# A change to a kernel

A Trainium2 kernel in raw Bass. Each change is traced through the code before it is run; then its result is given, and at the end why.

## The inputs

From the reference program:

~~~python
D_MODEL = 1024
BATCH = 1
SEQ = 512
DEPTH = 1
MIX_W = D_MODEL
HEAD_DIM = 64
ATTN_W = MIX_W // 2
N_ATTN_HEADS = ATTN_W // HEAD_DIM
N_KV_HEADS = 2
KV_W = N_KV_HEADS * HEAD_DIM
WINDOW = 128
BLOCK = 128
RET_W = MIX_W - ATTN_W
N_RET_HEADS = 4
RET_HEAD_DIM = RET_W // N_RET_HEADS
RET_CHUNK = 128
IN_W = ATTN_W + 2 * KV_W + 4 * RET_W
D_FF = 2816
CONV_WIDTH = 3
RMS_EPS = 1e-6
GN_EPS = 1e-6
MASK_VALUE = -1e30
DA_HEADS = 8
DA_V_DIM = 2 * HEAD_DIM
NSA_HEADS = 16
NSA_GROUPS = 2
NSA_HPG = NSA_HEADS // NSA_GROUPS
CMP_BLOCK = 32
CMP_STRIDE = 16
CMP_HIDDEN = 256
SLC_BLOCK = 64
SLC_TOPN = 16
WIN = 512
Q_BLOCK = 128
SLC_Q_BLOCK = 64
ROPE_THETA = 10000.0
EPS = 1e-6
NEG_INF = -1e30
FORCE_SCORE = 1e9
DA_QK_W = DA_HEADS * 2 * HEAD_DIM
DA_V_W = DA_HEADS * DA_V_DIM
NSA_Q_W = NSA_HEADS * HEAD_DIM
NSA_KV_W = NSA_GROUPS * HEAD_DIM
NSA_GATE_W = 3 * NSA_HEADS
IN_WIDTHS = (DA_QK_W, DA_QK_W, DA_V_W, NSA_Q_W) + (NSA_KV_W,) * 6 + (NSA_GATE_W, D_MODEL, D_MODEL)
def setup_inputs(seed=0):
    out = dict(first_inputs(seed))
    for name, value in second_inputs(seed + 1).items():
        if name != "x":
            out[name + "_2"] = value
    return out
def setup_inputs(seed=0):
    import zlib
    import numpy as np
    out = dict(_drawn_inputs(seed))
    spreads = {}
    factors = {'mix_post_norm': 3.039,
     'ffn_pre_norm': 3.095,
     'conv_b': 5.607,
     'ffn_post_norm': 4.585,
     'ffn1_norm_2': 4.334,
     'mix_norm_2': 2.907,
     'da_head_norm_2': 16.144,
     'cmp_pos_2': 7.091,
     'ffn2_norm_2': 4.927}
    for name, (base, spread) in spreads.items():
        noise = np.random.default_rng([zlib.crc32(name.encode()), seed]).standard_normal(out[name].shape)
        drawn = base * np.exp(spread * noise) if base else spread * noise
        out[name] = __import__('jax').numpy.asarray(drawn.astype(out[name].dtype))
    for name, factor in factors.items():
        out[name] = (out[name] * factor).astype(out[name].dtype)
    return out
~~~

## The kernel

This version passes the check below. Parts that the changes do not touch are left out, as marked.

~~~python
from contextlib import ExitStack
import numpy as np
import concourse.bass as bass
from concourse import mybir
F32 = mybir.dt.float32
F32R = mybir.dt.float32r
BF16 = mybir.dt.bfloat16
ACT = mybir.ActivationFunctionType
ALU = mybir.AluOpType
AX = mybir.AxisListType
P = 128
SEQ = 512
# ... lines 13 to 25 left out
HD = 64
# ... lines 27 to 31 left out
STAGES = [
# ... lines 33 to 53 left out
    ("da", 0, [0] * 8, [16, 16, 16, 16, 16, 16, 32, 0]),
# ... lines 55 to 70 left out
def counts():
    chunk, freed, filled = {}, {}, {}
    c, fr, fi = 0, [0] * 8, [0] * 8
    for name, n, streamed, other in STAGES:
        chunk[name], freed[name], filled[name] = c, list(fr), list(fi)
        c += n
        fr = [a + b + d for a, b, d in zip(fr, streamed, other)]
        fi = [a + b for a, b in zip(fi, other)]
# ... lines 79 to 84 left out
def program(nc, t, out, stop=None):
# ... lines 86 to 88 left out
    def on(name):
        return names.index(name) < last_stage
    n_chunks = N_CHUNKS if stop is None else CHUNK0[stop]
    with ExitStack() as ctx:
        def sb(name, shape, dt=F32):
            return ctx.enter_context(nc.sbuf_tensor(name, shape, dt))
        def sem(name):
            return ctx.enter_context(nc.semaphore(name))
# ... lines 97 to 192 left out
        Kh = at("Kh", 40, [P, 2, 2, SEQ], F32R)
# ... lines 194 to 263 left out
        full = [sem(f"full{b}") for b in range(8)]
        boot = sem("boot")
        boot2 = sem("boot2")
        boot3 = sem("boot3")
        x_ready = sem("x_ready")
        n_sq = sem("n_sq")
        r_sum = sem("r_sum")
        r_std = sem("r_std")
        xn_ready = sem("xn_ready")
        ht_hi = sem("ht_hi")
        roped = sem("roped")
        swapped = [sem(f"swapped{u}") for u in range(2)]
        post_used = sem("post_used")
        r_sq = sem("r_sq")
        l_max = sem("l_max")
        l_prob = sem("l_prob")
        l_hi = sem("l_hi")
        l_low = sem("l_low")
        l_done = sem("l_done")
        ct_hi = sem("ct_hi")
        ct_lo = sem("ct_lo")
        gn_mv = sem("gn_mv")
        gn_sd = sem("gn_sd")
        gn_rs = sem("gn_rs")
        cat_ret = sem("cat_ret")
        staged = sem("staged")
# ... lines 290 to 296 stand in the diff
        at_hi = sem("at_hi")
        qk_hi = sem("qk_hi")
        ks_f = sem("ks_f")
        ks_hi = sem("ks_hi")
        ks_lo = sem("ks_lo")
        vs_hi = sem("vs_hi")
        in_c2 = sem("in_c2")
        hid_v = sem("hid_v")
        kcb_zero = sem("kcb_zero")
        u_ready = sem("u_ready")
        g_ready = sem("g_ready")
        y_ready = sem("y_ready")
        u_max = sem("u_max")
        u_gate = sem("u_gate")
        u_prob = sem("u_prob")
        u_hi = sem("u_hi")
        o_low = sem("o_low")
        ca_hi = sem("ca_hi")
        vc_hi = sem("vc_hi")
        vc_zero = sem("vc_zero")
        yn_hi = sem("yn_hi")
        yn_lo = sem("yn_lo")
        mt_f = sem("mt_f")
        mt_hi = sem("mt_hi")
        mt_lo = sem("mt_lo")
        yd_out = sem("yd_out")
        yd_in = sem("yd_in")
        yd_norm = sem("yd_norm")
        in_cwv = sem("in_cwv")
        g_out = [sem(f"g_out{u}") for u in range(2)]
        g_in = [sem(f"g_in{u}") for u in range(4)]
        g_sig = sem("g_sig")
        y_hi = sem("y_hi")
        y_lo = sem("y_lo")
        da_sq = sem("da_sq")
        da_ss = sem("da_ss")
        da_sd = sem("da_sd")
        da_fin = sem("da_fin")
        cm_a = sem("cm_a")
        cm_s = sem("cm_s")
        cm_e = sem("cm_e")
        cm_p = sem("cm_p")
        f_out = sem("f_out")
        s_out = sem("s_out")
        LOCAL = [(0, 0, 0, 0), (0, 128, 128, 1), (1, 0, 384, 2), (1, 256, 640, 3)]
        TOTAL = 32
        TWIN_AT = {CHUNK0["vda"] + 4: (0,), CHUNK0["vda"] + 7: (1,), CHUNK0["nsf"]: (2, 3), CHUNK0["nsf"] + 1: (4, 5),
                   CHUNK0["nsf"] + 2: (6, 7)}
# ... lines 345 to 357 stand in the diff
            return 8 + t - t // 9 - 1 if t % 9 and t < 27 else None
        GAIN = [gpre0, gpre, gpre, gpre, gpre4]
        BEFORE = {1: ("out1", KT), 2: ("down1", FT), 3: ("down2", FT), 4: ("out2", KT)}
        AFTER = ["qa", "up1", "up2", "rope_dq", "up3"]
        def exists(t):
            return 0 <= t < TOTAL
        def width(t):
            return (t % 4 + 1) * P
        def span(it, scale, const, size):
            return slice(it * scale + const, it * scale + const + size)
        def four(a):
            return a.rearrange("p (k n) -> p k n", k=4)
        def bank_t(tt, half):
            return 2 * tt + half
        SWAP0 = {"rope_r": 0, "rope_dq": 8, "rope_dk": 16, "nsf": 24, "rope_q": 26}
        def swap_parts(n):
            return [(64, 0, 64), (0, 64, 64)] if n < 8 else [(32, 0, 32), (0, 32, 32), (96, 64, 32), (64, 96, 32)]
        def swap_done(n):
            return 16 * sum(len(swap_parts(j)) for j in range(n % 2, n + 1, 2))
        block = ctx.enter_context(nc.Block())
        @block.sync
        def _(sp):
            w = t["w_all"]
# ... lines 381 to 387 stand in the diff
            for n in range(3, SLOTS):
                sp.dma_start(raw[:, n, :], w[n]).then_inc(w_raw[n], 16)
            def swap(stage, c, bank, use, src, dst):
                n = SWAP0[stage] + c
                sp.wait_ge(free[bank], FREED[stage][bank] + use + 1)
                at_least(sp, roped, n - 1)
                for a, b, size in swap_parts(n):
                    sp.dma_start(dst[b:b + size, :], src[a:a + size, :]).then_inc(swapped[n % 2], 16)
            def swaps(m):
                if m == CHUNK0["rope_q"] and on("cmp"):
                    sp.wait_ge(yd_out, 16 * TT)
                    sp.wait_ge(da_sq, 2)
                    sp.dma_start(cw1v[:].rearrange("p j n -> p (j n)"), t["cw1"][1]).then_inc(in_cwv, 16)
                c = m - CHUNK0["rope_r"]
                if 0 <= c < 8 and on("rope_r"):
                    swap("rope_r", c, 6 + c % 2, c // 2, qkr[:, c, :], swp_r[:, c % 2, :])
                for stage, src, tile0, dst in (("rope_dq", qkd, 0, swp_d), ("rope_dk", qkd, 8, swp_d)):
                    c = m - CHUNK0[stage]
                    if 0 <= c < 8 and on(stage):
                        swap(stage, c, c % 4, c // 4, src[:, tile0 + c, :], dst[:, c % 2, :])
                c = m - CHUNK0["rope_q"]
                if 0 <= c < 8:
                    swap("rope_q", c, 6 + c % 2, c // 2, qn(c), qnr(c))
                if m in TWIN_AT and on("da"):
                    for head in TWIN_AT[m]:
                        u = head % 2
                        sp.wait_ge(k_hi, 2 * head + 2)
# ... lines 415 to 421 stand in the diff
                if m == CHUNK0["nst"] + 2 and on("cmp"):
                    sp.wait_ge(da_fin, 1)
                    for tt in range(TT):
                        sp.dma_start(y_dram[tt], YD[:, tt, :]).then_inc(yd_out, 16)
                c = m - CHUNK0["nsa"]
                if 0 <= c < 16:
                    sp.wait_ge(free[7], FREED["nsa"][7] + c + 1)
                    sp.dma_start(g_dram[c], gst[c % 2][:]).then_inc(g_out[c % 2], 16)
            for n in range(SLOTS, n_chunks):
                sp.wait_ge(w_used, n - SLOTS + 1)
                sp.dma_start(raw[:, n % SLOTS, :], w[n]).then_inc(w_raw[n % SLOTS], 16)
                swaps(n - SLOTS)
            if stop is None:
                for tt in range(TT):
                    sp.wait_ge(f_out, tt + 1)
                    sp.dma_start(out[tt * P:(tt + 1) * P, :], XN[:, tt, :]).then_inc(s_out, 16)
                sp.wait_ge(s_out, TT * 16)
            else:
                k = sum(4 for s in ("out1", "down1", "down2", "out2") if on(s))
                sp.wait_ge(x_ready, k)
                sp.dma_start(out.rearrange("(t p) d -> p t d", p=P), X[:]).then_inc(s_out, 16)
                sp.wait_ge(s_out, 16)
        @block.gpsimd
        def _(pl):
            def everywhere(v):
                return v.rearrange("(a n) -> a n", a=1).broadcast_to((P, v.shape[0]))
# ... lines 448 to 483 left out
            if on("da"):
                def qk_low(it, head):
                    u = head % 2
                    k = qkd[:, span(it, 2, 8 + head, 1), :].rearrange("p a n -> p (a n)")
                    if head >= 2:
                        pl.wait_ge(at_hi, 4 * (head - 2) + 3)
                    for m in range(2):
                        own = slice(HD * m, HD * m + HD)
                        pool.drain()
                        pool.tensor_copy(Kh[own, u, m, :], k[own, :])
                        pool.drain().then_inc(k_hi, 1)
                    for m in range(2):
                        own = slice(HD * m, HD * m + HD)
                        pool.drain()
                        pool.tensor_tensor(Kl[own, u, m, :], k[own, :], Kh[own, u, m, :], ALU.subtract).then_inc(st_lo, 1)
                    q = qkd[:, span(it, 2, head, 1), :].rearrange("p a n -> p (a n)")
                    for m in range(2):
                        own, other = slice(HD * m, HD * m + HD), slice(HD * (1 - m), HD * (1 - m) + HD)
                        pool.drain()
                        pl.wait_ge(st_hi, q_parts(head) + m + 1)
                        pool.tensor_tensor(Qst[other, u, m, :], q[own, :], Qst[own, u, m, :], ALU.subtract).then_inc(st_lo, 1)
                def v_low(it, head):
                    u = head % 2
                    pool.drain()
                    pl.wait_ge(st_hi, v_casts(head))
                    by_tile = lambda a: a.rearrange("p (t n) -> p t n", t=TT)
                    pool.tensor_tensor(by_tile(Vst[:, u, 1, :]), vd[:, :, span(it, 2 * P, head * P, P)],
                                       by_tile(Vst[:, u, 0, :]), ALU.subtract).then_inc(st_lo, 1)
                pl.wait_ge(roped, 8 + 16)
                for m in range(2):
                    other = slice(HD * (1 - m), HD * (1 - m) + HD)
                    for u in range(2):
# ... lines 516 to 523 stand in the diff
                v_low(0, 7)
                if on("cmp"):
                    pool.drain()
                    load(posT[:], t["posT"], in_pos)
                    load(cw1k[:].rearrange("p j n -> p (j n)"), t["cw1"][0], in_cw)
                pl.wait_ge(full[6], FILLED["da"][6] + TOTAL)
                load(cos[:], t["c_cos_n"], in_rope)
                load(sin[:], t["c_sin_n"], in_rope)
            if on("cmp"):
                def inputs(kv):
                    pl.wait_ge(free[7], FREED["nsf"][7] + kv + 1)
                    for jp in range(2):
                        for g in range(2):
                            h = slice(64 * g, 64 * g + 64)
                            src = kcv[h, kv, :].rearrange("p (n r a) -> p r n a", r=8, a=2)
                            pool.drain()
                            for part in range(2):
                                x = src[:, :, part:part + N_CMP, jp]
                                pz = posT[h, kv, 16 * part:16 * part + 16].rearrange("p (j a) -> p j a", a=2)[:, :, jp:jp + 1].broadcast_to((64, 8, N_CMP))
                                last = pool.tensor_tensor(cA[64 * jp:64 * jp + 64, kv, 8 * part:8 * part + 8, g * 31:(g + 1) * 31], x, pz, ALU.add)
                    last.then_inc(cm_a, 1)
                pl.wait_ge(in_pos, 16)
                inputs(0)
                load(w2k[:], t["w2k"], in_cw)
                load(w2v[:], t["w2v"], in_cw)
                inputs(1)
            if on("nsa"):
                def queries(h):
                    u = h % 2
                    own, other = slice(HD * u, HD * u + HD), slice(HD * (1 - u), HD * (1 - u) + HD)
                    x = qnr(h // 2)[own, :]
                    pool.drain()
                    pool.tensor_copy(QSn[own, u, :], x)
                    pool.drain()
                    pool.tensor_tensor(QSn[other, u, :], x, QSn[own, u, :], ALU.subtract).then_inc(staged, 1)
# ... lines 559 to 595 left out
        def _(pe):
# ... lines 597 to 698 left out
                    turn_tile(i, 2)
                    gemm_half(then, 0, 0)
                    turn_tile(i, 3)
                    gemm_half(then, 1, 0)
                    gemm_half(then, 2, 0)
                    gemm_half(then, 3, 0)
                for c in range(4):
                    gemm_half(then, c, 1)
            def ht_lhs(c):
                return HTh[:, c, :], HTl[:, c, :]
            def y_lhs(c):
                return Yh[:, c % Y_SLOTS, :], Yl[:, c % Y_SLOTS, :]
            def rope(stage):
                for c in range(4 if stage == "rope_dq" else 0, 8):
                    gemm_f(stage, c, c % 4, 0, 1, c // 4)
            def up(stage):
                for c in range(4, 2 * FT):
                    gemm_f(stage, c, c % 4, 0, 1, c // 4)
            def down(stage):
                i = int(stage[-1]) - 1
                for c in range(FT - TAIL):
                    pe.wait_ge(y_lo, FT * i + c + 1)
                    chunk_t(stage, c, *y_lhs(c), c == 0, False, tiles=(2, 3, 0, 1) if c == 0 else range(TT))
            def scores(t):
                i, u, b2 = t % 4, t // 4 % 2, 2 * (t % 2)
                w = width(t)
# ... lines 725 to 731 stand in the diff
                    dst = ps[b][:, 0:w]
                    tensor.matmul(dst, Qst[:, u, m, q], Kh[:, u, m, 0:w], start=True, stop=False)
                    tensor.matmul(dst, Qst[:, u, m, q], Kl[:, u, m, 0:w], start=False, stop=False)
                    tensor.matmul(ps[b][:, w - P:w], identb[:], causal, start=False, stop=True).then_inc(full[b], 1)
            def turn(t):
                pe.wait_ge(a_ready, t + 1)
                b = 4 + t % 2
                bank_free("da", b, t // 2)
                for j in range(width(t) // P):
                    last = tensor.transpose(ps[b][:, j * P:(j + 1) * P], Pb2[:, t % 2, 0, j * P:(j + 1) * P], ident[:])
                last.then_inc(full[b], 1)
            def values(t):
                u, n = t % 2, t % 4 + 1
                b = 6
                bank_free("da", b, t)
                if t % 4 == 0:
                    pe.wait_ge(st_lo, v_parts(t // 4))
                bank_free("da", 4 + u, t // 2 + 1)
                for j in range(n):
                    a = slice(j * P, (j + 1) * P)
                    last = three(ps[b][:, 0:P], ATdh[:, u, 0, a], ATdl[:, u, 0, a], Vst[:, t // 4 % 2, 0, a], Vst[:, t // 4 % 2, 1, a],
                                 j == 0, j == n - 1)
                last.then_inc(full[b], 1)
            def nsf_steps(a, b):
                for n in range(a, b):
                    c, k = n // 8, n % 8
# ... lines 758 to 812 left out
            if on("local"):
# ... lines 814 to 827 left out
                def local_turn(h):
                    x = PL[:, h % 2, :]
                    def turned(dst, i, own):
                        a = LOCAL[i][2] + (P if own and i else 0)
# ... lines 832 to 959 left out
            if on("da"):
# ... lines 961 to 1032 left out
            if on("nsa"):
# ... lines 1034 to 1079 left out
                        if k == 0:
                            pe.wait_ge(free[3], FREED["nsa"][3] + s + 1)
                        elif k == 1:
                            pe.wait_ge(free[4], FREED["nsa"][4] + s + 1)
                        elif k == 2:
                            pe.wait_ge(free[5], FREED["nsa"][5] + s + 1)
                        w = (4 - k) * P
                        v = vhl[m][:, k, g, :]
                        tensor.matmul(ps[b][:, k * P:], v, AUh[:, o:o + w], start=False, stop=False)
                        last = tensor.matmul(ps[b][:, k * P:], v, AUl[:, o:o + w], start=False, stop=m == 1 and k == 2)
                    if m == 1:
                        last.then_inc(full[b], 1)
                def gate_steps(c, first, end):
                    w = weights(CHUNK0["nsa"] + c)
                    if first == 0:
                        bank_free("nsa", 7, c)
                    for k in range(first, end):
                        a = slice(k * P, (k + 1) * P)
                        last = three(ps[7][:], Wh[:, w, a], Wl[:, w, a], HTh[:, k, :], HTl[:, k, :], k == 0, k == KT - 1)
                    if end == KT:
                        last.then_inc(w_used, 1)
                pe.wait_ge(ks_lo, 1)
                unit_scores(0)
                pe.wait_ge(free[7], FREED["rope_q"][7] + 4)
                cmp_scores(1)
                gate_steps(0, 0, 4)
# ... lines 1106 to 1113 stand in the diff
                        unit_scores(s + 2)
                    gate_steps(*GATE_AT[s])
                    unit_values(s)
            if on("pns"):
                def y_turn(r):
                    if r == 0:
                        pe.wait_ge(yd_norm, TT)
                    for k in range(4 * r, 4 * r + 4):
                        b = 4 + k % 4
                        bank_free("ydat", b, r)
                        for tt in range(TT):
                            last = tensor.transpose(ps[b][:, tt * P:(tt + 1) * P], YD[:, tt, k * P:(k + 1) * P], ident[:])
                        last.then_inc(full[b], 1)
                def project(stage, c, hh, hl, ready=None):
                    w = weights(CHUNK0[stage] + c)
                    bank_free(stage, c % 4, c // 4)
                    for k in range(KT):
                        if ready is not None:
                            ready(k)
                        a = slice(k * P, (k + 1) * P)
                        last = three(ps[c % 4][:], Wh[:, w, a], Wl[:, w, a], hh[:, k, :], hl[:, k, :], k == 0, k == KT - 1)
                    last.then_inc(w_used, 1)
                project("pns", 0, HTh, HTl, lambda k: pe.wait_ge(yn_lo, k + 1))
                for c in range(1, 4):
                    project("pns", c, HTh, HTl)
                y_turn(0)
# ... lines 1140 to 1156 left out
        def _(ac):
# ... lines 1158 to 1288 left out
                    scalar.copy(Yh[:, k % Y_SLOTS, :], Y[:, k, :]).then_inc(y_hi, 1)
                    split(CHUNK0[stage] + c + LEAD)
            def exps(t):
                w = width(t)
                u = t % 2
                for m in range(2):
                    b = 2 * u + m
                    ac.wait_ge(mx_done, 2 * t + m + 1)
                    scalar.activation(Pb2[:, u, m, 0:w], ps[b][:, 0:w], ACT.Exp, bias=nmx[:, u, m:m + 1],
                                      accum_out=rs[:, u, m:m + 1]).then_inc(free[b], 1)
            def high(t):
                w = width(t)
                u = t % 2
                filled("da", 4 + u, t // 2)
                at_least(ac, full[6], FILLED["da"][6] + t - 1)
                scalar.copy(ATdh[:, u, 0, 0:w], ps[4 + u][:, 0:w]).then_inc(at_hi, 1)
            def da_out(t):
                filled("da", 6, t)
                scalar.activation(YD[:, t % 4, span(0, 2 * P, t // 4 * P, P)], ps[6][:, 0:P], ACT.Copy,
                                  scale=rr[:, t % STEPS, 0:1]).then_inc(free[6], 1)
            def nsf_out(c):
                chunk_done("nsf", c)
                if c >= 2:
                    ac.wait_ge(st_lo, qk_parts((4, 7)[c - 2]) + 4)
                dst = kcv[:, c, :] if c < 2 else kraw[:, c - 2, :]
                scalar.copy(dst, ps[7][:]).then_inc(free[7], 1)
            def attention():
# ... lines 1316 to 1322 stand in the diff
                    if exists(t - 2):
                        da_out(t - 2)
                    high(t)
                    head = t // 4 + 2
                    if exists(t + 2):
                        exps(t + 2)
                    if t % 4 == 2 and head < 8:
                        q_high(head, 0)
                    if t % 4 == 3 and head < 8:
                        q_high(head, 1)
                    if t % 4 == 0 and t:
                        v_high(t // 4)
                    if t in HIGH_AT:
                        split(CHUNK0["vda"] + 7 + HIGH_AT.index(t) + LEAD)
                da_out(TOTAL - 2)
                da_out(TOTAL - 1)
            def q_high(head, m):
                u = head % 2
                own = slice(HD * m, HD * m + HD)
                scalar.copy(Qst[own, u, m, :], qkd[own, head, :]).then_inc(st_hi, 1)
            def qk_high(head):
                q_high(head, 0)
                q_high(head, 1)
            def v_high(head):
                u = head % 2
                if head == 0:
                    ac.wait_ge(free[6], FREED["da"][6])
# ... lines 1350 to 1366 left out
            for c in range(4):
                split(CHUNK0["qa"] + c + LEAD)
                chunk_done("qa", c)
                for m in range(2):
                    own = slice(HD * m, HD * m + HD)
                    last = scalar.activation(qa[c // 2][own, 2 * (c % 2) + m, :], ps[c][own, :], ACT.Copy, scale=HD ** -0.5)
# ... lines 1373 to 1449 left out
                def ret_high(h):
                    filled("cat", 6 + h % 2, h // 2)
                    scalar.copy(HTh[:, 4 + h, :], ps[6 + h % 2][:]).then_inc(ht_hi, 1)
                chunk_done("vg", KT - 1)
                norm_root(0)
                norm_root(1)
                ret_high(0)
                norm_root(2)
                ret_high(1)
                norm_root(3)
                ret_high(2)
                ret_high(3)
            splits_t("out1", KT - TAIL + 1)
            norm_post(1)
            up_conv("up1", 1)
            down("down1", 1)
            norm_post(2)
            up_swiglu("up2", 2)
            down("down2", 2)
            norm_plain(3)
            if on("rope_dq"):
                rope("rope_dq", 2, qkd, 0, HD ** -0.5)
                rope("rope_dk", 2, qkd, 8)
            if on("vda"):
                for c in range(7):
                    split(CHUNK0["vda"] + c + LEAD)
# ... lines 1476 to 1481 stand in the diff
            if on("da"):
                attention()
            if on("nsf"):
                scalar.drain().then_inc(da_fin, 1)
                for n in range(2):
                    scalar.activation(DSQ[n][:], YD[:, 2 * n:2 * n + 2, :], ACT.Square).then_inc(da_sq, 1)
                split(CHUNK0["nst"] + LEAD)
            if on("nst"):
                chunk_done("nst", 2)
                for tt in range(TT):
                    for m in range(2):
                        scalar.copy(vhl[m][:, tt, :, 0:HD], ps[tt][:, m * P:(m + 1) * P].rearrange("p (g d) -> p g d", g=2))
                for tt in range(TT):
                    scalar.activation(gates[:, tt, :], ps[tt][:, 2 * P:VG_W], ACT.Sigmoid).then_inc(vs_hi, 1)
            if on("nsf"):
                ac.wait_ge(da_ss, 2)
                scalar.activation(hsd[:], hss[:], ACT.Sqrt, scale=1.0 / P, bias=eps[:]).then_inc(da_sd, 1)
            if on("nst"):
                split(CHUNK0["nst"] + 1 + LEAD)
                split(CHUNK0["nst"] + 2 + LEAD)
            if on("cmp"):
                def hidden(kv):
                    filled("cmp", kv)
                    scalar.activation(hid[:, kv, :, :], ps[kv][:, 0:128].rearrange("p (a n) -> p a n", a=2)[:, :, 0:62],
                                      ACT.Gelu_apprx_tanh).then_inc(free[kv], 1)
                def cmp_keys():
# ... lines 1508 to 1519 left out
                def cmp_high(g):
                    for f in range(2):
                        filled("cmpa", 2 + g + f, TURN_USE[g][f])
                        scalar.copy(CAh[:, g, f, :], ps[2 + g + f][:]).then_inc(ca_hi, 1)
                for c in range(8):
# ... lines 1525 to 1539 left out
                            q = slice(32 * a, 32 * a + 32)
                            last = scalar.copy(vcz[q, :, a, 0:HD], ps[1][q, 0:2 * HD].rearrange("p (g d) -> p g d", g=2))
                        last.then_inc(vc_hi, 1)
                    if c == 6:
                        cmp_high(0)
            if on("nsa"):
                def unit_exps(s):
                    for n, (i, b, o) in enumerate(UNIT):
                        w = (i + 1) * P
                        ac.wait_ge(u_max, 4 * s + (1, 3, 3, 4)[n])
                        last = scalar.activation(PU[:, (s + 1) % 2, SCORE_AT[i]:SCORE_AT[i] + w], ps[b][:, o:o + w], ACT.Exp,
                                                 bias=umx[:, s % 2, i:i + 1], accum_out=usum[:, s % 2, i:i + 1])
                        if i != 2:
                            last.then_inc(free[b], 1)
                def unit_high(s):
                    filled("nsa", 3, s)
                    scalar.copy(AUh[:, 0:512], ps[3][:]).then_inc(u_hi, 1)
                    filled("nsa", 4, s)
                    scalar.copy(AUh[:, 512:1024], ps[4][:]).then_inc(u_hi, 1)
                    filled("nsa", 5, s)
                    scalar.copy(AUh[:, 1024:1280], ps[5][:, 0:256]).then_inc(u_hi, 1)
                def head_low(h):
                    filled("nsa", 6, h)
                    if h:
                        ac.wait_ge(free[6], FREED["nsa"][6] + h)
                    scalar.copy(olo[HD:P, :], ps[6][HD:P, :]).then_inc(o_low, 1)
                unit_exps(0)
# ... lines 1567 to 1574 stand in the diff
                        head_low(s // 2 - 1)
                    if s < 30:
                        unit_exps(s + 2)
                    c, first, end = GATE_AT[s]
                    if first == 0:
                        split(CHUNK0["nsa"] + c + LEAD)
            if on("pns"):
                def sigmoid(j):
                    ac.wait_ge(g_in[j % 4], 16 * (j // 4 + 1))
                    scalar.activation(ring[:, j % 4, :], ring[:, j % 4, :], ACT.Sigmoid).then_inc(g_sig, 1)
                def da_high(r):
                    for k in range(4 * r, 4 * r + 4):
                        filled("ydat", 4 + k % 4, r)
                        scalar.activation(HT2h[:, k, :], ps[4 + k % 4][:], ACT.Copy, scale=gains[:, 5, k:k + 1]).then_inc(ht_hi, 1)
                chunk_done("nsa", 15)
                for k in range(KT):
                    if k == KT - 1:
                        head_low(15)
                        ac.wait_ge(free[6], FREED["nsa"][6] + 16)
                    scalar.copy(HTh[:, k, :], qnr(k)).then_inc(yn_hi, 1)
                for c in range(8):
                    split(CHUNK0["pns"] + c + LEAD)
                    sigmoid(c)
                    if c == 3:
                        da_high(0)
                    if c == 5:
# ... lines 1601 to 1616 left out
        def _(ve):
# ... lines 1618 to 1776 left out
            def maxima(t):
                w = width(t)
                u = t % 2
                for m in range(2):
                    filled("da", 2 * u + m, t // 2)
                    vector.tensor_reduce(nmx[:, u, m:m + 1], ps[2 * u + m][:, 0:w], AX.X, ALU.max, negate=True).then_inc(mx_done, 1)
            def combine(t):
                w = width(t)
                u, v = t % 2, t % 4
                for m in range(2):
                    ve.wait_ge(free[2 * u + m], t // 2 + (FREED["da"][2 * u + m] + 1))
# ... lines 1788 to 1828 left out
            for c in range(4):
                split(CHUNK0["qa"] + c + LEAD)
                ve.wait_ge(qk_hi, c + 1)
                for m in range(2):
                    own, other = slice(HD * m, HD * m + HD), slice(HD * (1 - m), HD * (1 - m) + HD)
                    head = qa[c // 2][:, 2 * (c % 2) + m, :]
                    last = vector.scalar_tensor_tensor(out=head[other, :], in0=ps[c][own, :], scalar=HD ** -0.5, in1=head[own, :],
# ... lines 1836 to 1858 left out
            if on("local"):
                def rope_turned(c):
                    turned(c, swp_r)
                    vector.tensor_tensor(qkr[:, c, :], qkr[:, c, :], cos[:], ALU.mult)
                    vector.drain()
                    vector.tensor_tensor(qkr[:, c, :], qkr[:, c, :], swp_r[:, c % 2, :], ALU.add).then_inc(roped, 1)
# ... lines 1865 to 1887 left out
                    vector.tensor_tensor(ALl[:, 0:512], ps[2][:], ALh[:, 0:512], ALU.subtract).then_inc(free[2], 1)
                    ve.wait_ge(l_hi, 2 * h + 2)
                    vector.tensor_tensor(ALl[:, 512:896], ps[3][:, 0:384], ALh[:, 512:896], ALU.subtract).then_inc(free[3], 1)
                def local_sum(h):
                    ve.wait_ge(l_low, h + 1)
                    own = slice(HD * (h % 2), HD * (h % 2) + HD)
                    last = vector.tensor_tensor(CATT[own, h // 2, :], ps[4 + h % 2][0:HD, :], llo[HD:P, :], ALU.add)
                    last.then_inc(free[4 + h % 2], 1)
                    vector.drain().then_inc(l_done, 1)
                local_max(0)
                ve.wait_ge(qk_hi, 6)
                vector.tensor_tensor(vhla[:, :, :, HD:P], ps[2][:].rearrange("p (t g d) -> p t g d", t=TT, g=2), vhla[:, :, :, 0:HD],
                                     ALU.subtract).then_inc(free[2], 1)
                split(CHUNK0["rope_r"] + LEAD)
                local_gate(0)
                split(CHUNK0["rope_r"] + 1 + LEAD)
                local_max(1)
                rope_turned(0)
                split(CHUNK0["rope_r"] + 2 + LEAD)
                for h in range(8):
                    if h == 5:
                        local_max(7)
                    local_low(h)
                    if h < 7:
                        local_gate(h + 1)
                    if h < 5:
# ... lines 1914 to 1926 stand in the diff
                    k = c - 5
                    chunk_done("vg", k)
                    ve.wait_ge(ht_hi, 8 * HT_STAGES.index("cat") + k + 1)
                    vector.tensor_tensor(HTl[:, k, :], CATT[:, k, :], HTh[:, k, :], ALU.subtract).then_inc(ct_lo, 1)
                    if c < KT - 1:
                        split(CHUNK0["vg"] + c + LEAD)
                for tt in range(TT):
                    bank_done("vg", tt, 0)
                    vector.tensor_copy(vr[:, tt, :], ps[bank_t(tt, 0)][:]).then_inc(free[bank_t(tt, 0)], 1)
            if on("ret"):
                def decayed(h):
                    if h >= 2:
                        filled("ret", 4 + h % 2, h // 2 - 1)
                    for c in range(4):
                        filled("ret", c, h)
                        w = SEQ - c * P
                        o = [0, 512, 896, 1152][c]
                        vector.tensor_tensor(STs[h % 2][:, o:o + w], ps[c][:, 0:w], decay[:, h, 0:w], ALU.mult).then_inc(free[c], 1)
                def ret_stats(h):
                    filled("ret", 4 + h % 2, h // 2)
                    for i in range(4):
                        vector.bn_stats(bn[:, 4 * h + i, :], ps[4 + h % 2][:, i * P:(i + 1) * P])
                    vector.drain()
                    for i in range(4):
                        last = vector.bn_aggr(mv[:, 4 * h + i, :], bn[:, 4 * h + i, :])
                    vector.drain().then_inc(gn_mv, 1)
# ... lines 1953 to 2000 left out
            if on("da"):
# ... lines 2002 to 2035 left out
            if on("cmp"):
# ... lines 2037 to 2081 left out
                def cmp_low(g):
                    for f in range(2):
                        ve.wait_ge(ca_hi, 2 * g + f + 1)
                        vector.tensor_tensor(CAl[:, g, f, :], ps[2 + g + f][:], CAh[:, g, f, :], ALU.subtract).then_inc(free[2 + g + f], 1)
                for c in range(8):
# ... lines 2087 to 2106 left out
                    if c == 6:
# ... lines 2108 to 2113 left out
                        cmp_low(0)
                    split(CHUNK0["rope_q"] + c + LEAD)
            if on("nsa"):
# ... lines 2117 to 2122 left out
                    for b in range(3):
                        ve.wait_ge(free[b], FREED["nsa"][b] + s + 1)
                    vector.reciprocal(ugg[:, s % 2, :], usum[:, s % 2, :])
                    vector.drain()
                    vector.tensor_tensor(ugg[:, s % 2, :], ugg[:, s % 2, :], gates[:, :, 3 * h + 1 + m], ALU.mult).then_inc(u_gate, 1)
                def unit_low(s):
                    ve.wait_ge(u_hi, 3 * s + 1)
                    vector.tensor_tensor(AUl[:, 0:512], ps[3][:], AUh[:, 0:512], ALU.subtract).then_inc(free[3], 1)
                    ve.wait_ge(u_hi, 3 * s + 2)
                    vector.tensor_tensor(AUl[:, 512:1024], ps[4][:], AUh[:, 512:1024], ALU.subtract).then_inc(free[4], 1)
                    ve.wait_ge(u_hi, 3 * s + 3)
                    vector.tensor_tensor(AUl[:, 1024:1280], ps[5][:, 0:256], AUh[:, 1024:1280], ALU.subtract).then_inc(free[5], 1)
                def head_sum(h):
                    ve.wait_ge(o_low, h + 1)
                    own = slice(HD * (h % 2), HD * (h % 2) + HD)
                    vector.tensor_tensor(qnr(h // 2)[own, :], ps[6][0:HD, :], olo[HD:P, :], ALU.add).then_inc(free[6], 1)
                def gate_out(c):
                    chunk_done("nsa", c)
                    if c >= 2:
                        ve.wait_ge(g_out[c % 2], 16 * (c // 2))
                    vector.tensor_copy(gst[c % 2][:], ps[7][:]).then_inc(free[7], 1)
                unit_max(0)
                turn_query(7)
                unit_gate(0)
                cmp_shift(1)
                unit_max(1)
# ... lines 2149 to 2157 stand in the diff
                    if s and GATE_AT[s - 1][1] == 0:
                        split(CHUNK0["nsa"] + GATE_AT[s - 1][0] + LEAD)
                    unit_low(s)
                    if s and s % 2 == 0:
                        head_sum(s // 2 - 1)
                    if s < 30:
                        unit_max(s + 2)
                    c, first, end = GATE_AT[s]
                    if end == KT:
                        gate_out(c)
            if on("pns"):
                def da_low(r):
                    for k in range(4 * r, 4 * r + 4):
                        ve.wait_ge(ht_hi, 8 * HT_STAGES.index("ydat") + k + 1)
                        vector.scalar_tensor_tensor(out=HT2l[:, k, :], in0=ps[4 + k % 4][:], scalar=gains[:, 5, k:k + 1], in1=HT2h[:, k, :],
                                                    op0=ALU.mult, op1=ALU.subtract).then_inc(free[4 + k % 4], 1)
                def merge_low(c):
                    ve.wait_ge(mt_hi, c + 1)
                    vector.tensor_tensor(HTl[:, c, :], mrg_tile(c), HTh[:, c, :], ALU.subtract).then_inc(mt_lo, 1)
                chunk_done("nsa", 15)
                for k in range(KT):
                    if k == KT - 1:
                        head_sum(15)
                    ve.wait_ge(yn_hi, k + 1)
                    vector.tensor_tensor(HTl[:, k, :], qnr(k), HTh[:, k, :], ALU.subtract).then_inc(yn_lo, 1)
                for c in range(8):
# ... lines 2184 to 2338 left out
~~~

## The check

Each version is built for the chip and then run in the instruction-level simulator with its race detector on. The run must end, and the outputs must be finite and agree with the reference within bounds. A version can fail by a data race, a semaphore race, a deadlock, NaN or inf, wrong values, a read of memory that it has not written, or a refusal by the build. The simulator fills memory that was never written with NaN and refuses most reads of bytes that still belong to an earlier tile.

## Change 1, to the kernel above

~~~diff
--- before.py
+++ after.py
@@ -290,7 +290,7 @@
         st_hi = sem("st_hi")
         st_zero = sem("st_zero")
         st_lo = sem("st_lo")
-        k_twin = sem("k_twin")
+        k_twin = [sem(f"k_twin{u}") for u in range(2)]
         k_hi = sem("k_hi")
         mx_done = sem("mx_done")
         a_ready = sem("a_ready")
@@ -345,13 +345,13 @@
         HIGH_AT = (2, 6, 10, 18, 26)
         LOW_AT = (6, 10, 14, 22, 31)
         def qk_parts(head):
-            return (0, 5)[head] if head < 2 else 5 * head - 1
+            return (0, 4)[head] if head < 2 else 5 * head - 1
         def v_parts(head):
-            return min(9 + 5 * head, 40) if head else 5
+            return min(9 + 5 * head, 40)
         def q_parts(head):
-            return (0, 3)[head] if head < 2 else 3 * head - 1
+            return (0, 2)[head] if head < 2 else 3 * head - 1
         def v_casts(head):
-            return min(5 + 3 * head, 24) if head else 3
+            return min(5 + 3 * head, 24)
         def nsf_ends(t):
             return t // 9 if t % 9 == 0 and t // 9 < 4 else None
         def nsf_step(t):
@@ -381,7 +381,7 @@
             g = t["g_pre"][0]
             for tt in range(TT):
                 sp.dma_start(X[:, tt, :], t["x"][tt * P:(tt + 1) * P, :]).then_inc(in_x[tt], 16)
-                if tt == 0:
+                if tt == 1:
                     sp.dma_start(gpre0[:], g.rearrange("(a n) -> a n", a=1).broadcast_to((P, D))).then_inc(in_gain0, 16)
                 if tt:
                     sp.dma_start(raw[:, tt - 1, :], w[tt - 1]).then_inc(w_raw[tt - 1], 16)
@@ -415,7 +415,7 @@
                         for comp in range(2):
                             own = slice(HD * comp, HD * comp + HD)
                             other = slice(HD * (1 - comp), HD * (1 - comp) + HD)
-                            sp.dma_start(Kh[other, u, comp, :].bitcast(F32), Kh[own, u, comp, :].bitcast(F32)).then_inc(k_twin, 16)
+                            sp.dma_start(Kh[other, u, comp, :].bitcast(F32), Kh[own, u, comp, :].bitcast(F32)).then_inc(k_twin[u], 16)
                 if m == CHUNK0["nsf"] + 3 and on("nsf"):
                     for c in range(2):
                         swap("nsf", c, 7, 2 + c, kraw[:, c, :], swp_n[:, c, :])
@@ -516,8 +516,8 @@
                         last = pool.memset(Kl[other, u, m, :].bitcast(F32), 0.0)
                 last.then_inc(st_zero, 1)
                 qk_low(0, 0)
+                qk_low(0, 1)
                 v_low(0, 0)
-                qk_low(0, 1)
                 for head in range(2, 8):
                     qk_low(0, head)
                     v_low(0, head - 1)
@@ -725,7 +725,7 @@
                 q = slice(i * P, (i + 1) * P)
                 if i == 0:
                     pe.wait_ge(st_lo, qk_parts(t // 4) + 4)
-                    pe.wait_ge(k_twin, 32 * (t // 4) + 32)
+                    pe.wait_ge(k_twin[u], 32 * (t // 8) + 32)
                 for m in range(2):
                     b = b2 + m
                     bank_free("da", b, t // 2)
@@ -1106,8 +1106,9 @@
                 unit_scores(1)
                 gate_steps(0, 4, 8)
                 gate_steps(1, 0, 4)
-                gate_steps(1, 4, 8)
+                gate_steps(1, 4, 5)
                 cmp_turn(1)
+                gate_steps(1, 5, 8)
                 for s in range(32):
                     unit_turn(s)
                     if s < 30:
@@ -1316,7 +1317,6 @@
                 exps(0)
                 v_high(0)
                 exps(1)
-                qk_high(1)
                 for t in range(TOTAL):
                     if nsf_ends(t) is not None:
                         nsf_out(nsf_ends(t))
@@ -1476,6 +1476,8 @@
                     if c == 3 and on("da"):
                         ac.wait_ge(roped, 24)
                         qk_high(0)
+                    if c == 4 and on("da"):
+                        qk_high(1)
                 for tt in range(TT):
                     bank_done("vda", tt, 1)
                     scalar.copy(vd[:, tt, 512:], ps[bank_t(tt, 1)][:]).then_inc(free[bank_t(tt, 1)], 1)
@@ -1567,8 +1569,8 @@
                 cmp_exp(1)
                 split(CHUNK0["nsa"] + LEAD)
                 split(CHUNK0["nsa"] + 1 + LEAD)
+                cmp_high(1)
                 unit_exps(1)
-                cmp_high(1)
                 for s in range(32):
                     unit_high(s)
                     if s and s % 2 == 0:
@@ -1914,13 +1916,15 @@
                         local_max(h + 2)
                     if h:
                         local_sum(h - 1)
-                    if h < 7:
+                    if h < 5:
                         rope_turned(h + 1)
                     if h < 4:
                         split(CHUNK0["rope_r"] + h + 3 + LEAD)
                     if h == 5:
                         split(CHUNK0["rope_r"] + 7 + LEAD)
+                rope_turned(6)
                 local_sum(7)
+                rope_turned(7)
             if on("vg"):
                 splits_t("vg", 5)
                 for c in range(5, KT):
@@ -2149,9 +2153,9 @@
                 gate_out(0)
                 cmp_weigh(1)
                 split(CHUNK0["nsa"] + LEAD)
+                cmp_low(1)
                 split(CHUNK0["nsa"] + 1 + LEAD)
                 gate_out(1)
-                cmp_low(1)
                 for s in range(32):
                     if s < 31:
                         unit_gate(s + 1)
~~~

### Trace

1. The hunks, in order.
- `k_twin` becomes two semaphores.
- `qk_parts`, `v_parts`, `q_parts` and `v_casts` get new constants for heads 0 and 1.
- The `gpre0` load moves from `tt == 0` to `tt == 1`.
- The twin DMA increments `k_twin[u]`.
- Pool runs `qk_low(0, 1)` before `v_low(0, 0)`.
- PE waits `k_twin[u]` for `32 * (t // 8) + 32`.
- PE puts `cmp_turn(1)` inside the bank 7 gate group, after k=4.
- ACT moves `qk_high(1)` (Qst, st_hi) from the head of `attention` to `vda` c == 4.
- ACT puts `cmp_high(1)` before `unit_exps(1)`.
- VE defers `rope_turned(6)` and `rope_turned(7)`.
- VE puts `cmp_low(1)` before `split(nsa+1+LEAD)` and `gate_out(1)`.

2. st_hi, all on ACT. `qk_high(0)` gives 1, 2 at c == 3, and `qk_high(1)` gives 3, 4 at c == 4. `v_high(0)` should give 5; its increment is in left-out lines, but the old constants (3, then 5) imply one. Then t=2 gives 6, t=3 gives 7 and t=4 `v_high(1)` gives 8. Waits: `q_parts(0)` asks for 1, 2; `q_parts(1)=2` asks for 3, 4; `v_casts(0)=5`; `q_parts(2)=5` asks for 6, 7; `v_casts(1)=8`. At the end, 5 + 12 query casts + 7 value casts = 24, equal to `min(26, 24)`. All match.

3. st_lo, all on Pool. `qk_low` adds two for Kl and two for Qst. Head 0 ends at 4, head 1 at 8, v0 at 9, head 2 at 13, v1 at 14. PE waits `qk_parts+4` = 4, 8, 13 and `v_parts` = 9, 14. The last: 9 + 6·5 = 39, then v7 = 40, the cap. `nsf_out` uses heads 4 and 7 and keeps its formula: 19+4 = 23 and 34+4 = 38, which are where `qk_low(4)` and `qk_low(7)` end. No cast can be read early.

4. Could the new Pool order form a cycle? `qk_low(0,1)` needs st_hi 3 and 4, produced before ACT leaves its `vda` loop. `v_low(0,0)` needs 5 from `v_high(0)`, which follows. `values(0)` needs 9, and `qk_low(0,2)`, with its at_hi 3 wait, comes only after that. SP at `vda+7` needs `k_hi` 4, which now needs only st_hi 2 before it; formerly it also sat behind `v_low(0,0)`. Dependencies shrink there, so no cycle.

5. k_twin. Heads 0, 2, 4, 6 use `k_twin[0]` with two DMAs of 16 each. t=0 waits 32, t=8 waits 64, t=24 waits 128. Heads 1, 3, 5, 7 give 32 at t=4 and 128 at t=28. Can head 2's DMAs fill head 0's count? They need `k_hi` ≥ 6, which follows Pool's `pl.wait_ge(at_hi, 3)`. at_hi 3 is `high(2)`, which follows PE's `turn(2)` and so PE's wait at t=0. The Trainium skill's page on DMA bandwidth and descriptors warns that intermediate counts of a shared semaphore identify no transfer; the full 32 includes both components, and heads 0 and 1 no longer share a counter. The split closes that hazard.

6. Earlier writes into slot u=1. `qk_high(1)` reads `qkd` head 1 after `ac.wait_ge(roped, 24)`, one trip earlier on the same queue, so all rotary writes are complete. It writes `Qst[own, 1, m]`; Pool writes `Kh[own,1,m]` and `Kl[own,1,m]` after `roped` 24. Might those bytes still serve as an older buffer while `vda` runs? Pool's printed memset already writes `Kl[other, u, m]` for both u at this point, and slot 0 of Qst and Kh is used there too. For Qst slot 1 the placement line is left out, so this remains a residual risk, with no printed conflict. Pool's Qst write goes to the other half, after the matching st_hi wait.

7. The `gpre0` move. It increments `in_gain0` once as before, and its wait still asks for a full transfer. `raw` slots start at tt=1 unchanged, so nothing is dropped.

8. PE gate group. `gate_steps(1, 4, 5)` has first != 0 and end != KT, so it neither waits for the bank nor increments. `gate_steps(1, 5, 8)` continues k=5..7 without start and increments `w_used` at KT. Does `cmp_turn(1)` clear bank 7's bits? `cmp_high(1)` reads `ps[3]` and `ps[4]`, so the transposes target other banks. The PSUM page confines the clear to the bank written, so the partial sum survives.

9. Cycle check around nsa. `cmp_turn(1)` should need `cmp_exp(1)` and `cmp_weigh(1)`, both ahead of the splits on ACT and VE; its body is left out. ACT's `split(nsa+1+LEAD)` may wait for chunk nsa+1, which PE completes after `cmp_turn(1)` without asking for `cmp_high(1)`. ACT then runs `cmp_high(1)` and gives ca_hi 3 and 4, and VE's `cmp_low(1)` waits `2*1+f+1` = 3, 4. VE's `gate_out(1)` follows. SP blocks on it in `swaps(nsa+1)`, but the load of raw nsa+1+LEAD comes before that swap whenever LEAD ≤ SLOTS, which raw residency needs. VE's `split(nsa+LEAD)` still precedes `cmp_low(1)`. No loop closes.

10. `unit_exps(1)` now follows `cmp_high(1)`. Its scores were issued on PE before `cmp_turn(1)`, and `unit_max(1)` lies before `cmp_weigh(1)` on VE. It frees banks 0 to 2, which `unit_scores(2)` needs only after `cmp_turn(1)`. Bank counts for 3 and 4 still come from `cmp_low(1)` before `unit_low(0)`.

11. Rotary deferral. The loop does tiles 1..5 for h=0..4, then 6, `local_sum(7)`, 7: eight increments of `roped` in the same order. At h == 5, `split(rope_r+7+LEAD)` needs its raw chunk. SP may first have passed swap 6 at most, which asks `roped` ≥ 5, and VE has given 6. Swap 7 asks 6, also met. So neither the split nor the deferred tiles wait on a later VE instruction. Slot reuse in `swp_r` is held by `at_least(sp, roped, n - 1)`. `local_sum(7)` touches CATT and llo, which `rope_turned` does not, and its drain still raises `l_done`.

12. Weighing. Every count was rerun and agrees, the moved waits leave no cycle in the printed lines, and one extra semaphore is small growth. The riskiest new access is the earlier write of `Qst[own, 1, m]`; its source is closed by `ac.wait_ge(roped, 24)`, while its placement is unseen. The forecast is a pass.

Verdict before the run: it passes the check (chance of passing: 83 in 100).

### Result

The version passed the check. It also gave the right result on a Trainium2 chip.

## Why change 1 passed

A near version failed with a semaphore race:

~~~text
SemaphoreRace: SP (I-655) increments semaphore 167:k_twin from 32 to 48 and is not ordered after PE (I-7606)'s wait for it >= 32, which can be met by SP (I-646) (incremented it to 16), SP (I-647) (incremented it to 32) and also by SP (I-647) (incremented it to 32) and this update: on hardware the wait may pass after either.
~~~

From that version to this one:

~~~diff
--- before.py
+++ after.py
@@ -291,5 +291,5 @@
         st_zero = sem("st_zero")
         st_lo = sem("st_lo")
-        k_twin = sem("k_twin")
+        k_twin = [sem(f"k_twin{u}") for u in range(2)]
         k_hi = sem("k_hi")
         mx_done = sem("mx_done")
@@ -416,5 +416,5 @@
                             own = slice(HD * comp, HD * comp + HD)
                             other = slice(HD * (1 - comp), HD * (1 - comp) + HD)
-                            sp.dma_start(Kh[other, u, comp, :].bitcast(F32), Kh[own, u, comp, :].bitcast(F32)).then_inc(k_twin, 16)
+                            sp.dma_start(Kh[other, u, comp, :].bitcast(F32), Kh[own, u, comp, :].bitcast(F32)).then_inc(k_twin[u], 16)
                 if m == CHUNK0["nsf"] + 3 and on("nsf"):
                     for c in range(2):
@@ -726,5 +726,5 @@
                 if i == 0:
                     pe.wait_ge(st_lo, qk_parts(t // 4) + 4)
-                    pe.wait_ge(k_twin, 32 * (t // 4) + 32)
+                    pe.wait_ge(k_twin[u], 32 * (t // 8) + 32)
                 for m in range(2):
                     b = b2 + m
~~~

The new Pool order runs `qk_low(0, 1)` before `v_low(0, 0)`. Earlier, `v_low(0, 0)` waited for a cast that ACT issues in `v_high(0)`, after `exps(0)`. That follows `mx_done` and so PE's scores and PE's first `k_twin` wait. Head 1's k_hi 4, and with it SP's DMAs, therefore came after that wait. The change removes this chain: head 1 now needs only st_hi 2 before its k_hi reaches 4.

With one semaphore, head 1's first DMA can raise the count while PE still waits for head 0's 32. The message shows this: I-655 moves `k_twin` from 32 to 48, unordered after I-7606's wait, which I-647 and I-655 can then meet together. The differing lines, `.then_inc(k_twin[u], 16)` and `pe.wait_ge(k_twin[u], 32 * (t // 8) + 32)`, keep the two heads on separate counts.

Reuse within one count stays ordered. Head 2's DMAs need k_hi 6, behind at_hi 3, hence `turn(2)` and PE's t=0 wait. Head 3's sit behind at_hi 7, hence `turn(6)` and the t=4 wait. The rule comes from the message; the DMA page gives its hardware ground, that two DMAs in flight on one semaphore can fill each other's count.

The trace in hindsight. The forecast was right. Step 5 decided it: it asked whether a later head could fill an earlier head's count and closed the question with at_hi 3. It traced only head 2; head 3 closes the same way through at_hi 7. Step 4 saw that SP's head 1 transfer had left `v_low(0,0)`, but did not say that this removed the order which protected the shared semaphore. Step 2's increment in `v_high(0)`, step 6's slot placement, step 7's gain wait, step 8's `cmp_turn` banks and step 9's split waits and `LEAD` rested on left-out lines. The simulator pass and the correct chip result leave no failure for the placement doubt in step 6.

To carry over. When a reordering lets a producer run ahead, check whether the removed wait also kept its next DMA increments behind a consumer's wait on the same semaphore. If the semaphore is split by slot, recompute the wait values and find the chain that orders each slot's next increment.
